# Feed-forward block: finer ordering of the seven-product output chunks, the weight-sum loads, and scratch space for the final normalisation

A Trainium2 kernel in Tile, reviewed for correctness before it was run.

## The reference

~~~python
import jax, jax.numpy as jnp
from jax import lax
import numpy as np
D_MODEL = 1024
BATCH = 1
SEQ = 512
DEPTH = 2
DEC_BATCH = 8
DEC_SEQ = 16
PAST_LEN = 512
CHUNK = 64
LEFT_CHUNKS = 8
BAND_LEFT = LEFT_CHUNKS * CHUNK
BAND = BAND_LEFT + CHUNK
N_HEADS = 16
HEAD_DIM = D_MODEL // N_HEADS
CONV_WIDTH = 31
CONV_HIST = CONV_WIDTH - 1
FFN_HIDDEN = -(-8 * D_MODEL // (3 * 256)) * 256
REL_CLIP = 128
N_REL = 2 * REL_CLIP + 1
N_A_LAYERS = DEPTH // 2
N_B_LAYERS = DEPTH - N_A_LAYERS
EPS = 1e-6
NEG_INF = -1e30
kernel_name = "yoco_conformer_chunk_band_attention_stream_step"
def rms_norm(x, g):
    xf = x.astype(jnp.float32)
    y = xf * lax.rsqrt(jnp.mean(xf * xf, axis=-1, keepdims=True) + EPS)
    return (y * g.astype(jnp.float32)).astype(x.dtype)
def layer_norm(x, g, b):
    xf = x.astype(jnp.float32)
    mu = jnp.mean(xf, axis=-1, keepdims=True)
    var = jnp.mean(jnp.square(xf - mu), axis=-1, keepdims=True)
    y = (xf - mu) * lax.rsqrt(var + EPS)
    return (y * g.astype(jnp.float32) + b.astype(jnp.float32)).astype(x.dtype)
def swiglu_ffn(h, g, w_in, w_out):
    a, b = jnp.split(rms_norm(h, g) @ w_in, 2, axis=-1)
    return h + (jax.nn.silu(a) * b) @ w_out
def conv_module(h, hist, g, w_pw1, b_pw1, w_dw, b_dw, ln_g, ln_b, w_pw2, b_pw2):
    a, gate = jnp.split(rms_norm(h, g) @ w_pw1 + b_pw1, 2, axis=-1)
    glu = a * jax.nn.sigmoid(gate)
    full = jnp.concatenate([hist.astype(glu.dtype), glu], axis=1)
    y = lax.conv_general_dilated(
        full, w_dw[:, None, :].astype(full.dtype), window_strides=(1,), padding="VALID",
        dimension_numbers=("NWC", "WIO", "NWC"), feature_group_count=D_MODEL) + b_dw
    y = jax.nn.silu(layer_norm(y, ln_g, ln_b))
    return h + y @ w_pw2 + b_pw2, full[:, -CONV_HIST:]
def rel_bias_band(table, n_q, n_k, left):
    dist = jnp.arange(n_q)[:, None] + left - jnp.arange(n_k)[None, :]
    idx = jnp.clip(dist, -REL_CLIP, REL_CLIP) + REL_CLIP
    return table[:, idx].astype(jnp.float32)
def band_attention_prompt(q, k, v, table):
    B, T, H, Dh = q.shape
    nc = T // CHUNK
    scale = HEAD_DIM ** -0.5
    pad = ((0, 0), (BAND_LEFT, 0), (0, 0), (0, 0))
    kp = jnp.pad(k, pad)
    vp = jnp.pad(v, pad)
    bias = rel_bias_band(table, CHUNK, BAND, BAND_LEFT)
    q_chunks = q.reshape(B, nc, CHUNK, H, Dh).transpose(1, 0, 2, 3, 4)
    def one_chunk(args):
        c, q_blk = args
        start = c * CHUNK
        k_blk = lax.dynamic_slice_in_dim(kp, start, BAND, axis=1)
        v_blk = lax.dynamic_slice_in_dim(vp, start, BAND, axis=1)
        s = jnp.einsum("bqhd,bkhd->bhqk", q_blk, k_blk).astype(jnp.float32) * scale + bias
        valid = (start - BAND_LEFT + jnp.arange(BAND)) >= 0
        s = jnp.where(valid[None, None, None, :], s, NEG_INF)
        p = jax.nn.softmax(s, axis=-1).astype(v_blk.dtype)
        return jnp.einsum("bhqk,bkhd->bqhd", p, v_blk)
    out = lax.map(one_chunk, (jnp.arange(nc), q_chunks))
    return out.transpose(1, 0, 2, 3, 4).reshape(B, T, H * Dh)
def band_attention_sample(q, k_all, v_all, table):
    B, S, H, Dh = q.shape
    W = k_all.shape[1] - S
    scale = HEAD_DIM ** -0.5
    bias = rel_bias_band(table, S, W + S, W)
    s = jnp.einsum("bqhd,bkhd->bhqk", q, k_all).astype(jnp.float32) * scale + bias
    p = jax.nn.softmax(s, axis=-1).astype(v_all.dtype)
    return jnp.einsum("bhqk,bkhd->bqhd", p, v_all).reshape(B, S, H * Dh)
def run_trunk(x, conv_hist, past_k, past_v,
              norm_conv, w_pw1, b_pw1, w_dw, b_dw, ln_g, ln_b, w_pw2, b_pw2,
              norm_kv, w_kv, norm_attn, w_q, w_o, rel_bias,
              norm_ffn, w_ffn_in, w_ffn_out, norm_final):
    B, T, _ = x.shape
    h = x
    new_hist = []
    k = v = None
    for l in range(DEPTH):
        if l < N_A_LAYERS:
            h, st = conv_module(h, conv_hist[l], norm_conv[l], w_pw1[l], b_pw1[l], w_dw[l],
                                b_dw[l], ln_g[l], ln_b[l], w_pw2[l], b_pw2[l])
            new_hist.append(st)
        else:
            if l == N_A_LAYERS:
                k, v = jnp.split(rms_norm(h, norm_kv) @ w_kv, 2, axis=-1)
                k = k.reshape(B, T, N_HEADS, HEAD_DIM)
                v = v.reshape(B, T, N_HEADS, HEAD_DIM)
            j = l - N_A_LAYERS
            q = (rms_norm(h, norm_attn[j]) @ w_q[j]).reshape(B, T, N_HEADS, HEAD_DIM)
            if past_k is None:
                o = band_attention_prompt(q, k, v, rel_bias[j])
            else:
                o = band_attention_sample(q, jnp.concatenate([past_k.astype(k.dtype), k], axis=1),
                                          jnp.concatenate([past_v.astype(v.dtype), v], axis=1),
                                          rel_bias[j])
            h = h + o @ w_o[j]
        h = swiglu_ffn(h, norm_ffn[l], w_ffn_in[l], w_ffn_out[l])
    return rms_norm(h, norm_final), jnp.stack(new_hist, axis=0), k, v
def setup_inputs(seed: int = 0) -> dict:
    key = jax.random.key(seed)
    ks = jax.random.split(key, 32)
    D, F, HD = D_MODEL, FFN_HIDDEN, N_HEADS * HEAD_DIM
    cache_rows = min(BAND_LEFT, PAST_LEN)
    def nrm(k, shape, scale):
        return jax.random.normal(k, shape, jnp.float32) * scale
    return {
        "x_prompt": nrm(ks[0], (BATCH, SEQ, D), 1.0),
        "x_sample": nrm(ks[1], (DEC_BATCH, DEC_SEQ, D), 1.0),
        "cache_conv": nrm(ks[2], (N_A_LAYERS, DEC_BATCH, CONV_HIST, D), 0.5),
        "cache_k": nrm(ks[3], (DEC_BATCH, cache_rows, N_HEADS, HEAD_DIM), 1.0),
        "cache_v": nrm(ks[4], (DEC_BATCH, cache_rows, N_HEADS, HEAD_DIM), 1.0),
        "norm_conv": 1.0 + nrm(ks[5], (N_A_LAYERS, D), 0.01),
        "w_pw1": nrm(ks[6], (N_A_LAYERS, D, 2 * D), D ** -0.5),
        "b_pw1": nrm(ks[7], (N_A_LAYERS, 2 * D), 0.01),
        "w_dw": nrm(ks[8], (N_A_LAYERS, CONV_WIDTH, D), CONV_WIDTH ** -0.5),
        "b_dw": nrm(ks[9], (N_A_LAYERS, D), 0.01),
        "ln_g": 1.0 + nrm(ks[10], (N_A_LAYERS, D), 0.01),
        "ln_b": nrm(ks[11], (N_A_LAYERS, D), 0.01),
        "w_pw2": nrm(ks[12], (N_A_LAYERS, D, D), D ** -0.5),
        "b_pw2": nrm(ks[13], (N_A_LAYERS, D), 0.01),
        "norm_kv": 1.0 + nrm(ks[14], (D,), 0.01),
        "w_kv": nrm(ks[15], (D, 2 * HD), D ** -0.5),
        "norm_attn": 1.0 + nrm(ks[16], (N_B_LAYERS, D), 0.01),
        "w_q": nrm(ks[17], (N_B_LAYERS, D, HD), D ** -0.5),
        "w_o": nrm(ks[18], (N_B_LAYERS, HD, D), HD ** -0.5),
        "rel_bias": nrm(ks[19], (N_B_LAYERS, N_HEADS, N_REL), 0.2),
        "norm_ffn": 1.0 + nrm(ks[20], (DEPTH, D), 0.01),
        "w_ffn_in": nrm(ks[21], (DEPTH, D, 2 * F), D ** -0.5),
        "w_ffn_out": nrm(ks[22], (DEPTH, F, D), F ** -0.5),
        "norm_final": 1.0 + nrm(ks[23], (D,), 0.01),
    }
def reference(x_prompt, x_sample, cache_conv, cache_k, cache_v,
              norm_conv, w_pw1, b_pw1, w_dw, b_dw, ln_g, ln_b, w_pw2, b_pw2,
              norm_kv, w_kv, norm_attn, w_q, w_o, rel_bias,
              norm_ffn, w_ffn_in, w_ffn_out, norm_final):
    weights = (norm_conv, w_pw1, b_pw1, w_dw, b_dw, ln_g, ln_b, w_pw2, b_pw2,
               norm_kv, w_kv, norm_attn, w_q, w_o, rel_bias,
               norm_ffn, w_ffn_in, w_ffn_out, norm_final)
    B, T, _ = x_prompt.shape
    zero_hist = jnp.zeros((N_A_LAYERS, B, CONV_HIST, D_MODEL), x_prompt.dtype)
    y_prompt, conv_prompt, k_full, v_full = run_trunk(x_prompt, zero_hist, None, None, *weights)
    keep = min(BAND_LEFT, T)
    k_prompt = k_full[:, T - keep:]
    v_prompt = v_full[:, T - keep:]
    y_sample, conv_sample, k_sample, v_sample = run_trunk(x_sample, cache_conv, cache_k, cache_v, *weights)
    return (y_prompt, y_sample, conv_prompt, conv_sample, k_prompt, v_prompt, k_sample, v_sample)
_drawn_inputs = setup_inputs
def setup_inputs(seed=0):
    import zlib
    import numpy as np
    out = dict(_drawn_inputs(seed))
    spreads = {}
    factors = {'norm_conv': 5.064,
     'b_pw1': 5.259,
     'b_dw': 3.99,
     'ln_g': 7.641,
     'ln_b': 7.876,
     'b_pw2': 4.632,
     'norm_kv': 23.48,
     'norm_attn': 33.34,
     'rel_bias': 10.666,
     'norm_ffn': 6.19,
     'norm_final': 33.823,
     'cache_k': 4.098,
     'cache_v': 8.0}
    for name, (base, spread) in spreads.items():
        noise = np.random.default_rng([zlib.crc32(name.encode()), seed]).standard_normal(out[name].shape)
        drawn = base * np.exp(spread * noise) if base else spread * noise
        out[name] = __import__('jax').numpy.asarray(drawn.astype(out[name].dtype))
    for name, factor in factors.items():
        out[name] = (out[name] * factor).astype(out[name].dtype)
    return out
~~~

## The kernel before

This version passed the check below.

Parts that the change does not touch are left out, as marked.

~~~python
from contextlib import ExitStack
import concourse.bass as bass
import concourse.tile as tile
from concourse import mybir
from concourse._compat import with_exitstack
from concourse.masks import make_identity
F32 = mybir.dt.float32
F32R = mybir.dt.float32r
I32 = mybir.dt.int32
AF = mybir.ActivationFunctionType
ALU = mybir.AluOpType
PSUM = bass.MemoryType.PSUM
P = 128
D = 1024
KT = D // P
F = 2816
FT = F // P
H = 16
NP = H // 2
DH = 64
T = 512
NB = 8
SB = 16
W = 31
HIST = W - 1
SEG = HIST + SB
NSC = NB * SEG
NPC = HIST + T + 2
RELW = 384
NT = T + NB * SB
EPS = 1e-6
NEG = -1e30
GR = ((0, 256), (256, 384))
GS = ((0, 320), (320, 320))
FP = (8, 4)
HP = 2000
CUT, LCUT, SQCUT = 8, (5, 5), (1, 8)
PO = {2: 0, 4: 1}
# ... lines 39 to 41 left out
SQ = 'aaaaaaaa'
C01 = 4
NB1 = 2
CVT = 4
HA = T + NB * SB - 320 - NB * SB
NXA, NXB = NB * SEG + HIST + HA, HIST + 320
SSQ = 'avavavav'
SCUT = 8
CB, QB, KB = 8, 1, 1
NSTD = 3
NH = NT // 2
X11, X21, XT2, XT1, XT3, XT4, X22 = range(7)
NCH, CW = 3, 6
HIX = {X11: 0, X21: 1, XT1: 2, XT2: 3, XT3: 4, X22: 5, XT4: 6}
QORD = "50 a0 10 a1 20 51 11 60 30 21 70 61 31 40 52 71 12 22 41 62 32 53 72 13 23 42 63 33"
BO = "a0 s0 a1 s1 b0 b1 t0 p0 c0 t1 c1"
BL = "a0 s0 o2 a1 o2 s1 o2 t0 o2 b0 b1 o2 c0 t1 o2 c1 o2 p0 o2"
SSQ1 = 'ppapappp'
LNO = ((0, 1, 4, 5, 6, 2, 3, 7), (0, 1, 4, 2, 3, 5, 6, 7))
PLAN = ("a0 y x1 b0 b1 q0 dp1s0 c2 ds1p2 D3 C4 S3 q3 ds2 C5 E6 S4 A4 F6 B4 E7 S5 A5 F7 S6 A6 S7 "
        "A7 n0 B5 L7 B6 B7 s0 n1 w0 w1")
V_NCONV, V_BPW1, V_BDW, V_LNG, V_LNB, V_BPW2 = 0, 8, 24, 32, 40, 48
V_NKV, V_NATT, V_NFFN, V_NFIN, V_N = 56, 64, 72, 88, 96
V_DW, V_DW4, V_NDW = 0, KT * W, KT * W + KT * 32
@with_exitstack
def tile_trunk(ctx, tc, xT, vecs, hist, w_pw1, w_pw2, w_in0, w_out0, w_os0, w_in1, w_out1, w_os1,
               w_kq, w_v, w_o, rel, kc, vc, y_out, convp_out, convs_out, k_out, v_out):
    nc = tc.nc
    cst = ctx.enter_context(tc.tile_pool(name="cst", bufs=1))
    wp = ctx.enter_context(tc.tile_pool(name="wp", bufs=2))
    early = tps = ExitStack()
    xp = early.enter_context(tc.tile_pool(name="xp", bufs=1))
    w2 = early.enter_context(tc.tile_pool(name="w2", bufs=2, space=PSUM))
    uid = [0]
    gr = list(GS)
    tw = [320]
    sqt = ["sq", "acc", 1]
    mm = tps.enter_context(tc.tile_pool(name="mm0", bufs=4, space=PSUM))
    tp = tps.enter_context(tc.tile_pool(name="tp0", bufs=2))
# ... lines 81 to 83 left out
    def mmt(n=512):
        return mm.tile([P, n], F32, tag="mm", name=nm("mm"))
    def w2t():
        return w2.tile([P, 1024], F32, tag="w2", name=nm("w2"))
    h = cst.tile([P, KT, NT], F32, name="h", tag="h")
    def load_x(g):
        g0, n = gr[g]
        for k in range(0, KT, 4):
            nc.sync.dma_start(h[:, k:k + 4, g0:g0 + n], xT[g][:, k:k + 4, :])
    load_x(0)
    vec = cst.tile([P, V_N], F32, name="vec", tag="vec")
    nc.scalar.dma_start(vec, vecs[:, 0:V_N])
    ident = cst.tile([P, P], F32, name="ident", tag="ident")
    make_identity(nc, ident)
    mhalf = cst.tile([P, 4], F32, name="mhalf", tag="mhalf")
    nc.gpsimd.memset(mhalf, -0.5)
    onec = cst.tile([P, 1], F32, name="onec", tag="onec")
    nc.gpsimd.memset(onec, 1.0 / D)
    hb1 = cst.tile([P, 2 * KT], F32, name="hb1", tag="hb1")
# ... lines 103 to 106 left out
    def wsplit(src, k, n, parts=1, pool=0, cuts=1, gains=None):
        raw = wp.tile([P, 2048], F32, tag="raw", name=nm("raw"))
        hi = wp.tile([P, 2048], F32R, tag="whi", name=nm("whi"))
        lo = wp.tile([P, 2048], F32R, tag="wlo", name=nm("wlo"))
# ... lines 111 to 138 left out
    def new_xs(g):
        n = gr[g][1]
        return (xp.tile([P, KT, n], F32R, tag=f"xh{g}", name=nm("xh")),
                xp.tile([P, KT, n], F32R, tag=f"xl{g}", name=nm("xl")))
    def mm3(ps, wts, xs):
        last = len(wts) - 1
        for i, ((wh, wl), (xh, xl)) in enumerate(zip(wts, xs)):
# ... lines 146 to 148 left out
    def square(s, n, eng="a", q=None):
        if q is None:
            q = tp.tile([P, tw[0]], F32, tag=sqt[0], name=nm("sq"))
# ... lines 152 to 159 left out
    def colmean(st, pieces, n, cut, tag, eng=nc.gpsimd, accp=None):
# ... lines 161 to 163 left out
        for s in pieces[:cut]:
# ... lines 165 to 167 left out
            if acc is None:
                acc = accp or tp.tile([P, tw[0]], F32, tag=sqt[1], name=nm("acc"), bufs=sqt[2])
            eng.tensor_tensor(out=acc[:, :n], in0=prev, in1=s(), op=ALU.add)
            prev = acc[:, :n]
        if prev is not None:
            srcs.append(lambda: prev)
        srcs += pieces[cut:]
        w = len(srcs)
        for k, f in enumerate(srcs):
            s = f()
            for t, a in enumerate(tiles(n)):
                nc.tensor.matmul(st[:, 512 + t * w + k:513 + t * w + k], s[:, a:a + P],
                                 onec, start=True, stop=True)
        r = tp.tile([P, 4], F32, tag=tag, name=nm(tag))
        if w > 1:
            nc.vector.tensor_reduce(out=r[:, :nt],
                                    in_=st[:, 512:512 + nt * w].rearrange("p (t k) -> p t k", k=w),
                                    op=ALU.add, axis=mybir.AxisListType.X)
            return r, r[:, :nt]
        return r, st[:, 512:512 + nt]
    def spread(st, r, n):
        for t, a in enumerate(tiles(n)):
            nc.tensor.matmul(st[:, a:a + P], r[:, t:t + 1].to_broadcast([P, P]), ident,
                             start=True, stop=True)
        return st[:, :n]
    def rsqrt(y, v):
        u = tp.tile([P, 4], F32, tag="rsu", name=nm("rsu"))[:, :y.shape[-1]]
# ... lines 195 to 200 left out
            nc.vector.scalar_tensor_tensor(out=y, in0=u, scalar=1.5, in1=y, op0=ALU.add,
                                           op1=ALU.mult)
    def rstd_bc(pieces, n, engs=SQ, cut=CUT, r2=None, eng=nc.gpsimd, newton=False,
                accp=None, sqs=None):
        st = w2t()
        nt = len(tiles(n))
        r, v = colmean(st, [lambda s=s, e=e, i=i: square(s, n, e, sqs if sqs is None else sqs[:, i, :])
                         for i, (s, e) in enumerate(zip(pieces, engs))], n,
                       cut, "rst", eng, accp)
        nc.vector.tensor_scalar(out=r[:, :nt], in0=v, scalar1=EPS, scalar2=None,
                                op0=ALU.add)
        if r2 is None:
            r2 = tp.tile([P, 4], F32, tag="rst2", name=nm("rst2"))
        if newton:
            rsqrt(r2[:, :nt], r[:, :nt])
        else:
            nc.gpsimd.tensor_tensor(out=r2[:, :nt], in0=r[:, :nt], in1=mhalf[:, :nt], op=ALU.pow)
        return spread(st, r2, n), r2
    def hp(g, k):
        g0, n = gr[g]
        return h[:, k, g0:g0 + n]
    def rms(g, gain, engs=SQ, cut=CUT, eng=nc.gpsimd, hold=None):
        n = gr[g][1]
        bc, _ = rstd_bc([hp(g, k) for k in range(KT)], n, engs, cut, None, eng,
                        accp=hold and hold())
        xh, xl = new_xs(g)
        for k in range(KT):
            t = hold() if hold and k < 2 else tp.tile([P, tw[0]], F32, tag="n1", name=nm("n1"),
                                                       bufs=NB1)
            nc.vector.scalar_tensor_tensor(out=t[:, :n], in0=hp(g, k), scalar=col(gain, k),
                                           in1=bc, op0=ALU.mult, op1=ALU.mult)
            xsplit(t[:, :n], xh[:, k, :], xl[:, k, :])
        return xh, xl, None, None
    def rms_late(g, gain, engs=SQ, cut=CUT):
        n = gr[g][1]
        xh, xl = new_xs(g)
        for k in range(KT):
            src = hp(g, k)
            if gain is not None:
                t = tp.tile([P, tw[0]], F32, tag="n1", name=nm("n1"), bufs=NB1)
                nc.vector.tensor_scalar(out=t[:, :n], in0=src, scalar1=col(gain, k),
                                        scalar2=None, op0=ALU.mult)
                src = t[:, :n]
            xsplit(src, xh[:, k, :], xl[:, k, :])
        rt = cst.tile([P, 4], F32, tag=f"rt{g}", name=nm("rt"))
        with tc.high_priority(offset=HP):
            bc, _ = rstd_bc([hp(g, k) for k in range(KT)], n, engs, cut, rt,
                            nc.vector if g else nc.gpsimd)
        b = xp.tile([P, n], F32, tag=f"bc{g}", name=nm("bc"))
        nc.scalar.activation(out=b, in_=bc, func=AF.Copy)
        return xh, xl, b, rt
    def xk(x, ks):
        return [(x[0][:, k, :], x[1][:, k, :]) for k in ks]
    def ffn(l, w_in, w_out, w_os, tail, hf):
        nonlocal w2, mm, tp
        def fpool(name, bufs, **kw):
            return hf.enter_context(tc.tile_pool(name=f"{name}{l}", bufs=bufs, reuse_waits="tile",
                                                 **kw))
        xo = fpool("xo", 1)
        XH, XL = [None] * 7, [None] * 7
        def new_x(i):
            for t, v in ("H", XH), ("L", XL):
                v[i] = xo.tile([P, 4, NH], F32R, name=nm(f"X{t}{i}"), tag=f"X{t}{i}")
# ... lines 264 to 270 left out
        hpf = hs.enter_context(tc.tile_pool(name="hpf", bufs=1, reuse_waits="tile"))
# ... lines 272 to 274 left out
        def two(i, dt=F32R):
            return hpf.tile([P, 2, NH], dt, tag=f"d{i}", name=nm("hid"))
        def one(i, dt=F32R):
            return hpf.tile([P, NH], dt, tag=f"o{i}", name=nm("hid"))
# ... lines 279 to 284 left out
        def wraw():
            return wp.tile([P, 2048], F32, tag="raw", name=nm("raw"))
        wbig = [[wp.tile([P, 2048], F32R, tag="w" + t, name=nm("w" + t)) for t in ("hi", "lo")]
                for _ in range(2)]
        slots = [(wx.tile([P, 512], F32R, tag=f"shi{i}", name=nm("shi"), bufs=1),
                  wx.tile([P, 512], F32R, tag=f"slo{i}", name=nm("slo"), bufs=1), 0)
# ... lines 291 to 293 left out
        def slot():
            turn[0] += 1
            hi, lo, o = slots[(turn[0] - 1) % len(slots)]
            return (hi, lo), o
        def w_std(src, small):
            raw = wraw()
            if small:
                ws = [slot() for _ in range(3)]
                ws.append(([two(i).rearrange("p a n -> p (a n)") for i in (12, 13)], 0))
            else:
                ws = [slot() for _ in range(4)]
            for i in range(0, 2048, 1024):
                nc.sync.dma_start(raw[:, i:i + 1024], src[:, i:i + 1024])
                with tc.high_priority(offset=HP):
                    n = 512 if small else 1024
                    for j in range(i, i + 1024, n):
                        cut(*ws[j // 512], raw[:, j:j + n])
            return ws[1], ws[0], ws[2], ws[3]
        def w_seven(src, out=False):
            n = src.shape[-1] // 4
            raw, ws = wraw(), {}
            s1 = wx.tile([P, 512], F32, tag="s1", name=nm("s1"))[:, :n]
            nc.sync.dma_start(s1, src[:, 2 * n:3 * n])
            nc.sync.dma_start(raw[:, :4 * n], src)
            a12, a11, a21, a22 = (raw[:, n * i:n * i + n] for i in range(4))
            with tc.high_priority(offset=HP):
                nc.gpsimd.dma_start(s1, src[:, 3 * n:4 * n], accum_op=add)
                for x in ((XT1, X11, X21, XT2, X22, XT3, XT4) if out else
                          (X11, X21, XT2, XT1, XT3, XT4, X22)):
                    if x == XT2:
                        nc.vector.tensor_tensor(out=a21, in0=a11, in1=a21, op=add)
                        nc.vector.tensor_tensor(out=a11, in0=s1, in1=a11, op=add)
                    elif x == X22:
                        nc.vector.tensor_tensor(out=a12, in0=a12, in1=a11, op=add)
                    ws[x] = slot()
                    cut(*ws[x], {XT1: s1, X11: a11, X21: a12, XT2: a11, X22: a12, XT3: a21,
                                 XT4: a22}[x])
            return ws
        def product(pt, w, xs, first, o=0):
            (hi, lo), o0 = w
            for k, (xh, xl) in enumerate(xs):
                c = slice(o0 + k * P, o0 + k * P + P)
                for i, (wt, v) in enumerate(((hi[:, c], xh), (lo[:, c], xh), (hi[:, c], xl))):
                    nc.tensor.matmul(pt, wt, v, start=(first and k == i == 0),
                                     stop=(k == len(xs) - 1 and i == 2), skip_group_check=True)
        def xproduct(pt, w, x, first):
            product(pt, w, [(XH[x][:, k, :], XL[x][:, k, :]) for k in range(4)], first)
        def keep(tag, pt):
            t = tp.tile([P, NH], F32, tag=tag, name=nm(tag))
            with tc.high_priority(offset=HP):
                nc.scalar.activation(out=t, in_=pt, func=AF.Copy)
            return t
        def plus(t, pt):
            with tc.high_priority(offset=HP):
                nc.vector.tensor_tensor(out=t, in0=pt, in1=t, op=add)
        def silu(t, src):
            with tc.high_priority(offset=HP):
                nc.scalar.activation(out=t, in_=src, func=AF.Silu)
        def std(ws, half, sink):
            pa, pb = mmt()[:, :NH], mmt()[:, :NH]
            for k, x in enumerate(((X11, X21), (XT4, X22))[half]):
                xproduct(pa, ws[k], x, k == 0)
                xproduct(pb, ws[2 + k], x, k == 0)
            t = tp.tile([P, NH], F32, tag="t1", name=nm("t1"))
            silu(t, pa)
            sink(half, t, pb)
        def gate(out, a, b, neg):
# ... lines 361 to 366 left out
        def plain(hid):
            def sink(half, a, b):
                with tc.high_priority(offset=HP):
                    gate(a, a, b, True)
                    put(*[x[:, half, :] for x in hid], a)
            return sink
        def combined(HH, HL, kp, second, held, neg, early=None):
            def own(c, src):
                for H_, j in ((HH, 2 * HIX[c]), (HL, 2 * HIX[c] + 1)):
                    if kp == 0:
                        t = two(j)
# ... lines 378 to 381 left out
            def sink(half, a, b):
                if early is not None and half == 0:
                    t = early
                else:
                    tag = f"B{half}{int(second)}"
                    t = tp.tile([P, NH], F32, tag=tag, name=nm(tag), bufs=1)
                with tc.high_priority(offset=HP):
                    gate(t, a, b, neg)
                    if half == 0:
# ... lines 391 to 396 left out
                    else:
                        t1, b21, b12 = held
                        minus(t1, t1, t)
                        own(XT2, t1)
                        own(X22, t)
                        nc.vector.tensor_tensor(out=b12, in0=t, in1=b12, op=sub)
                        own(XT3, b12)
                        minus(b21, t1, b21)
                        own(XT4, b21)
            return sink
        def seven(src, sink, before):
            ws = w_seven(src)
            pa, pb = mmt()[:, :NH], mmt()[:, :NH]
            xproduct(pa, ws[X11], X11, True)
            t1 = keep("t1", pa)
            before(0)
            xproduct(pb, ws[X21], X21, True)
            plus(t1, pb)
            silu(t1, t1)
            before(1)
            xproduct(pa, ws[XT2], XT2, False)
            t2 = keep("t2", pa)
            pe = mmt()[:, :NH]
            xproduct(pe, ws[XT1], XT1, True)
            xproduct(pa, ws[XT3], XT3, False)
            t3 = keep("t3", pa)
            plus(t3, pe)
            def after(i):
                if i == 0:
                    xproduct(pa, ws[XT4], XT4, False)
                    sink(0, t1, pa)
                else:
                    xproduct(pe, ws[X22], X22, False)
                    plus(t2, pe)
                    silu(t2, t2)
                    sink(1, t2, t3)
            return after
        def out_chunk(c, HH, HL, after):
            ws, pts = {}, {}
            prod = {5: ("e", XT1, True, 1, 1), 1: ("a", X11, True, 0, 0),
                    2: ("b", X21, True, 0, 0), 6: ("a", XT2, False, 1, 0),
                    3: ("e", X22, False, 1, 0), 7: ("a", XT3, False, 1, 1),
                    4: ("a", XT4, False, 0, 1)}
            def go(i, u):
                if u not in ws:
                    o = (4 * c + u) * 12 * P
                    ws[u] = w_seven(w_os[:, o:o + 12 * P], True)
                b, x, first, half, row = prod[i]
                if first:
                    pts[b, u] = mmt()[:, :NH]
                pt = pts[b, u]
                product(pt, ws[u][x], list(zip(HH[x], HL[x])), first)
                hv = h[:, 2 * u + row, half * NH:half * NH + NH]
                with tc.high_priority(offset=HP):
                    nc.vector.tensor_tensor(out=hv, in0=hv, in1=pt, op=sub if row else add)
            for t in QORD.split():
                if t[0] == "a":
                    after(int(t[1]))
                else:
                    go(int(t[0]), int(t[1]))
            return lambda i: go((7, 4)[i], 3)
        def stats(half):
            bc, _ = rstd_bc([h[:, k, half * NH:half * NH + NH] for k in range(KT)], NH, SQ, 6, None,
                            (nc.gpsimd, nc.vector)[half], half == 1)
            nc.scalar.activation(out=bcw[half], in_=bc, func=AF.Copy)
        def xnorm(t, half, k0):
            for k in range(4):
                nc.vector.scalar_tensor_tensor(out=t[k],
                                               in0=h[:, k0 + k, half * NH:half * NH + NH],
                                               scalar=col(V_NFFN + l * KT, k0 + k),
                                               in1=bcw[half], op0=mult, op1=mult)
        def xput(x, t):
            for k in range(4):
                put(XH[x][:, k, :], XL[x][:, k, :], t[k])
        def xsub(out, a, b, neg=False):
            for k in range(4):
                if neg:
# ... lines 474 to 480 left out
        b11 = one(6, F32)
        with tc.high_priority(offset=HP):
            stats(0)
            xnorm(x11, 0, 0)
# ... lines 485 to 487 left out
        HH, HL = {}, {}
        helds = [[None] * 3, [None] * 3]
        sinks = [combined(HH, HL, jj // 2, jj % 2, helds[jj // 2], False,
                          b11 if jj == 2 else None)
                 for jj in range(NSTD)]
# ... lines 493 to 514 left out
        with tc.high_priority(offset=HP):
            xput(XT4, x21)
        def idle(i):
            pass
        after = idle
        for c in range(NCH):
            for jj in range(NSTD if c == 0 else 0, CW):
                if jj % 2 == 0:
                    held = [None] * 3
                if jj == NSTD and c == 0:
                    held = helds[1]
                after = seven(w_in[CW * c + jj], combined(HH, HL, jj // 2, jj % 2, held, True),
                              after)
            after = out_chunk(c, HH, HL, after)
            HH, HL = {}, {}
        hids = [(two(2 * jj), two(2 * jj + 1)) for jj in range(FT - NCH * CW)]
        for jj, hid in enumerate(hids):
            after = seven(w_in[NCH * CW + jj], plain(hid), after)
        after(0)
        after(1)
        done = []
        for m0 in (0, 4):
            raw, w = wraw(), wbig[m0 // 4]
            nc.sync.dma_start(raw.rearrange("p (m c) -> p m c", m=4),
                              w_out[m0:m0 + 4].rearrange("m p c -> p m c"))
            with tc.high_priority(offset=HP):
                for o in range(0, 2048, 1024):
                    cut(w, o, raw[:, o:o + 1024])
            done += [(m0 + i, [(w[0][:, b:b + P], w[1][:, b:b + P])
                               for b in range(512 * i, 512 * i + 512, P)]) for i in range(4)]
        for g0, n in tail:
            for m, w in done:
                pt = mmt()
                mm3(pt[:, :n], w, [[x.rearrange("p a n -> p (a n)")[:, g0:g0 + n] for x in t]
                                   for t in hids])
                with tc.high_priority(offset=HP):
                    nc.vector.tensor_tensor(out=h[:, m, g0:g0 + n], in0=pt[:, :n],
                                            in1=h[:, m, g0:g0 + n], op=add)
        hs.close()
    cv = early
    cp = cv.enter_context(tc.tile_pool(name="cp", bufs=1))
    dr = cv.enter_context(tc.tile_pool(name="dr", bufs=2, space=bass.MemoryType.DRAM))
    dwv = cp.tile([P, V_NDW], F32, name="dwv", tag="dwv")
    def load_hist(c0, c1):
        nc.sync.dma_start(gs[:, c0:c1], hist[:, c0:c1])
    def dcol(i):
        return dwv[:, i:i + 1]
    gall = cp.tile([P, KT, NSC + NPC], F32, name="gall", tag="gall")
    gs = gall[:, :, 0:NSC].rearrange("p k (s w) -> p k s w", w=SEG)
    gp = gall[:, :, NSC:]
    nc.gpsimd.memset(gp[:, :, 0:HIST], 0.0)
    nc.gpsimd.memset(gp[:, :, HIST + T:], 0.0)
    i4 = cst.tile([P, 32], F32, name="i4", tag="i4")
    nc.gpsimd.tensor_tensor(out=i4, in0=ident[:, 0:32], in1=ident[:, 32:64], op=ALU.add)
    for b in range(2, 4):
        nc.gpsimd.tensor_tensor(out=i4, in0=i4, in1=ident[:, 32 * b:32 * b + 32], op=ALU.add)
    y = [cp.tile([P, KT, NH], F32, name=f"y{g}", tag=f"y{g}") for g in range(2)]
    w00 = wsplit(w_pw1[0], 16, P, cuts=4, pool=PL1[0])
    with tc.high_priority(offset=2 * HP):
        xs = [rms(0, V_NCONV, SSQ, SCUT, nc.vector), None]
    load_hist(0, 2)
    w01 = wsplit(w_pw1[1], 16, P, cuts=C01, pool=PL1[1])
    nc.scalar.dma_start(dwv, vecs[:, V_N:])
    def w4t():
        return cp.tile([P, 1024], F32, tag="w4", name=nm("w4"), bufs=3)
    def glu(c, g, wh, wl, mid=None):
        glu_(c, g, wh, wl, mid)
        if g == 0:
            nc.sync.dma_start(convs_out[:, c], gs[:, c])
    def glu_(c, g, wh, wl, mid):
        n = gr[g][1]
        ps = []
        for ab in range(2):
            pt = mmt()
            mm3(pt[:, :n], [(wh[:, (ab * 8 + k) * P:(ab * 8 + k + 1) * P],
                             wl[:, (ab * 8 + k) * P:(ab * 8 + k + 1) * P]) for k in range(KT)],
                xk(xs[g], range(KT)))
            ps.append(pt[:, :n])
            if mid and ab == 0:
                mid()
        with tc.high_priority(offset=HP):
            t = tp.tile([P, tw[0]], F32, tag="t1", name=nm("t1"))
            nc.scalar.activation(out=t[:, :n], in_=ps[1], func=AF.Tanh, scale=0.5,
                                 bias=hb1[:, KT + c:KT + c + 1])
            a = tp.tile([P, tw[0]], F32, tag="t2", name=nm("t2"))
# ... lines 600 to 611 left out
    def to_y(c, o, n, src, **kw):
        for g in range(2):
            u, v = max(o, g * NH), min(o + n, g * NH + NH)
            if u < v:
                nc.scalar.activation(out=y[g][:, c, u - g * NH:v - g * NH], in_=src[:, u - o:v - o],
                                     **kw)
    def taps(c, part, j):
        if part:
            return gp[:, c, j:j + T]
# ... lines 621 to 638 left out
    def conv_pool(c):
        acc = cp.tile([P, T], F32, tag="ca", name=nm("ca"))
        for j in range(W):
            wj = dcol(V_DW + c * W + j)
            pr = acc if j == 0 else cp.tile([P, T], F32, tag="cvt", name=nm("cvt"), bufs=CVT)
# ... lines 644 to 655 left out
    def conv_shift(c, tag, c0, n, late=False):
        nt = NXA if tag == "a" else NXB
        sc = dr.tile([P, nt], F32, tag="s" + tag, name=nm("s" + tag), bufs=3)[:, 0:n]
        nc.sync.dma_start(sc, gall[:, c, c0:c0 + n])
        return (lambda: conv_read(sc, tag, n, nt)) if late else conv_read(sc, tag, n, nt)
    def conv_read(sc, tag, n, nt):
        x4 = cp.tile([P, 4, nt], F32, tag="x" + tag, name=nm("x" + tag), bufs=2)
        for s in range(4):
            nc.sync.dma_start(x4[32 * s:32 * s + 32, :, 0:n - s],
                              sc[:, s:n].rearrange("(q p) w -> p q w", q=4))
        return x4
    def conv_pe(c, part):
        w4, xa, xb = x4s[c]
        pt = mmt()
        n = {"S": NB * SB, "A": HA, "B": NH}[part]
        for tg in range(8):
            r = 96 if tg == 7 else P
            for q in range(4):
                if part == "S":
                    mv = xa[0:r, q, 0:NSC].rearrange("p (s w) -> p s w", w=SEG)
                    mv = mv[:, :, 4 * tg:4 * tg + SB]
                elif part == "A":
                    mv = xa[0:r, q, NSC + 4 * tg:NSC + 4 * tg + n]
                else:
                    mv = xb[0:r, q, 4 * tg:4 * tg + n]
                nc.tensor.matmul(pt[32 * q:32 * q + 32, 0:n], w4[0:r, 4 * tg + q, :], mv,
                                 start=(tg == 0), stop=(tg == 7))
        o = {"S": 0, "A": NB * SB, "B": NH}[part]
        to_y(c, o, n, pt, func=AF.Identity, bias=col(V_BDW, c))
    def conv_ln(g):
        n = gr[g][1]
        mu = w2t()
        order = LNO[g]
        r, v = colmean(mu, [lambda c=c: y[g][:, c, :] for c in order], n, LCUT[g], "mst")
        if v is not r:
            nc.vector.tensor_copy(r[:, :len(tiles(n))], v)
        spread(mu, r, n)
        for c in order:
            nc.vector.tensor_tensor(out=y[g][:, c, :], in0=y[g][:, c, :], in1=mu[:, :n],
                                    op=ALU.subtract)
        sq = xp.tile([P, KT, n], F32, tag="xl1", name=nm("sql"))
        bc, _ = rstd_bc([y[g][:, c, :] for c in order], n, SQ, SQCUT[g], sqs=sq)
        z = new_xs(g)
        with tc.high_priority(offset=HP * (1 - g)):
            for c in range(KT):
                yc = y[g][:, c, :]
                nc.vector.tensor_tensor(out=yc, in0=yc, in1=bc, op=ALU.mult)
                s = cp.tile([P, T], F32, tag="cvt", name=nm("cvt"), bufs=CVT)[:, :n]
                nc.scalar.activation(out=s, in_=yc, func=AF.Silu, scale=col(V_LNG, c),
# ... lines 705 to 707 left out
    def pw2(g, z):
        n = gr[g][1]
        for m2 in M2[g]:
# ... lines 711 to 715 left out
            for i in range(2):
                m = 2 * m2 + i
                pt = mmt()
                mm3(pt[:, :n], [(wh[:, (i * 8 + k) * P:(i * 8 + k + 1) * P],
                                 wl[:, (i * 8 + k) * P:(i * 8 + k + 1) * P]) for k in range(KT)],
                    xk(z, range(KT)))
                nc.vector.scalar_tensor_tensor(out=hp(g, m), in0=pt[:, :n], scalar=col(V_BPW2, m),
                                               in1=hp(g, m), op0=ALU.add, op1=ALU.add)
    zs, pws, x4s = {}, {0: w00, 1: w01}, {}
    def step(op, arg):
        c = int(arg[-1]) if arg else 0
        if op == "a":
            glu(c, 0, *pws[c])
        elif op == "b":
            glu(c, 1, *pws[c])
        elif op == "c":
            w = pws.get(c) or wsplit(w_pw1[c], 16, P, pool=PL1[c])
            pws[c + 1] = wsplit(w_pw1[c + 1], 16, P)
            load_hist(c, c + 1)
# ... lines 735 to 781 left out
    op_ = early.enter_context(tc.tile_pool(name="op", bufs=1, reuse_waits="tile"))
    xp = early.enter_context(tc.tile_pool(name="xp1", bufs=1, reuse_waits="tile"))
    w2 = early.enter_context(tc.tile_pool(name="w2c", bufs=2, space=PSUM, reuse_waits="tile"))
    mm = tps.enter_context(tc.tile_pool(name="mm3", bufs=4, space=PSUM, reuse_waits="tile"))
    tp = tps.enter_context(tc.tile_pool(name="tp2", bufs=2, reuse_waits="tile"))
# ... lines 787 to 789 left out
    am = at.enter_context(tc.tile_pool(name="am", bufs=2, space=PSUM))
    mm = at.enter_context(tc.tile_pool(name="mm1", bufs=2, space=PSUM))
    def amt():
        return am.tile([P, 512], F32, tag="am", name=nm("am"))
    sp = at.enter_context(tc.tile_pool(name="sp", bufs=2))
    ap = at.enter_context(tc.tile_pool(name="ap", bufs=1))
    qbd = []
    for i in range(2):
        q = ap.tile([P, NB, 2, SB], F32, name=f"qbd{i}", tag=f"qbd{i}")
        nc.gpsimd.memset(q, 0.0)
        qbd.append(q)
    t256 = cst.tile([P, H], F32, name="t256", tag="t256")
    L = P * RELW
    nc.sync.dma_start(t256, bass.AP(tensor=rel.tensor, offset=rel.offset, ap=[[0, P], [L, H]]))
    BP = ap.tile([P, 2, 512], F32, name="BP", tag="BP")
    nc.gpsimd.memset(BP[:, :, 0:256], 0.0)
    BS = ap.tile([P, 576], F32, name="BS", tag="BS")
    nc.gpsimd.memset(BS[:, 0:384], 0.0)
    nc.gpsimd.memset(BS[:, 512:576], NEG)
    ts_ = cst.tile([P, NP], F32, name="t256s", tag="t256s")
# ... lines 810 to 815 left out
    def bias_load(p):
# ... lines 817 to 825 left out
        bt = ap.tile([P, 160], F32, tag="bt", name=nm("bt"), bufs=1)
# ... lines 827 to 840 left out
    GKQ = [((2 * k + t) * P, (2 * k + t + 1) * P, col(base, k))
           for t, base in enumerate((V_NKV, V_NATT)) for k in range(KT)]
    GV = [(k * 256, (k + 1) * 256, col(V_NKV, k)) for k in range(KT)]
    SOFF = {3: 0, 2: 512, 0: 896, 1: 1024}
    POFF = (0, 512, 1024, 896)
    def softmax_rows(S, mx, sm, tiles):
        k = len(tiles)
        nb = ap.tile([P, 4], F32, tag="nb", name=nm("nb"), bufs=3)
# ... lines 849 to 853 left out
        rs = ap.tile([P, 4], F32, tag="rs", name=nm("rs"), bufs=3)
# ... lines 855 to 861 left out
    def proj_kq(p):
        wh, wl = wsplit(w_kq[p], 16, P, gains=GKQ)
        kt = op_.tile([P, NT], F32, tag="kt", name=nm("kt"), bufs=2)
        qt = op_.tile([P, NT], F32, tag="qt", name=nm("qt"), bufs=QB)
# ... lines 866 to 882 left out
    def proj_v(r):
        wh, wl = wsplit(w_v[r], 8, 256, gains=GV)
        VT = ap.tile([P, 5, 256], F32, tag="vt", name=nm("vt"), bufs=2)
# ... lines 886 to 914 left out
    ORD = (3, 2, 0, 1)
    def head_a(p, hh):
        kt, qt = kts[p], qts[p]
        r = slice(hh * DH, hh * DH + DH)
        S = sp.tile([P, 1280], F32, tag="S", name=nm("S"))
        mx = ap.tile([P, 4], F32, tag="mx", name=nm("mx"), bufs=3)
        sm = ap.tile([P, 4], F32, tag="sm", name=nm("sm"), bufs=3)
# ... lines 922 to 924 left out
        KK = ap.tile([P, 512], F32R, tag="KK", name=nm("KK"), bufs=KB)
        KL = ap.tile([P, 512], F32R, tag="KL", name=nm("KL"), bufs=KB)
        QQ = ap.tile([P, 512], F32R, tag="QQ", name=nm("QQ"), bufs=KB)
# ... lines 928 to 955 left out
    def head_b(S):
        PT = sp.tile([P, 1280], F32, tag="PT", name=nm("PT"))
# ... lines 958 to 972 left out
    def pair_c(p, PTs):
        VT = vts[p // 2]
# ... lines 975 to 984 left out
    def samp_a(p, u, st):
        qb, kt = qbd[p % 2], kts[p]
        cache = []
        for src in (kc[p, u], vc[p, u].rearrange("p b k d -> p b (k d)")):
            for i in range(2):
                t = ap.tile([P, 2, 512], F32, tag="cache", name=nm("cache"), bufs=CB)
                nc.sync.dma_start(t, src[:, 2 * i:2 * i + 2, :])
                cache.append(t)
        KC, VC = cache[:2], cache[2:]
# ... lines 994 to 1000 left out
        S = ap.tile([P, 576], F32, tag="Ss", name=nm("Ss"), bufs=2)
        mx = ap.tile([P, 4], F32, tag="mx", name=nm("mx"), bufs=3)
        sm = ap.tile([P, 4], F32, tag="sm", name=nm("sm"), bufs=3)
# ... lines 1004 to 1006 left out
    def samp_b(u, S):
# ... lines 1008 to 1013 left out
        PT = ap.tile([P, 640], F32, tag="PTs", name=nm("PTs"), bufs=1)
# ... lines 1015 to 1017 left out
    def samp_c(p, u, PT, rs, VC):
        v0 = 64 * u
        VT = vts[p // 2]
# ... lines 1021 to 1032 left out
        os_ = ap.tile([P, P], F32, tag="os", name=nm("os"), bufs=1)
# ... lines 1034 to 1057 left out
    for p in range(NP):
        bias_load(p)
        if p < NP - 1:
            oT[p] = (op_.tile([P, NT], F32R, tag="ohi", name=nm("ohi"), bufs=3),
                     op_.tile([P, NT], F32R, tag="olo", name=nm("olo"), bufs=3))
        else:
            oT[p] = (op_.tile([P, NT], F32, tag="kt", name=nm("ohi"), bufs=2).bitcast(F32R),
                     op_.tile([P, NT], F32, tag="qt", name=nm("olo"), bufs=QB).bitcast(F32R))
        ha, sa, pt, ps = {}, {}, {}, {}
        for op in (BL if p == NP - 1 else BO).split():
            i = int(op[1])
            if op[0] == "a":
                ha[i] = head_a(p, i)
# ... lines 1071 to 1078 left out
            elif op[0] == "o":
                if fill is None:
                    fill = halves(i)
                with tc.issue_after(step_end[0]):
                    next(fill)
            else:
                pair_c(p, (pt[0], pt[1]))
        if p + 1 < NP:
            run(proj_kq(p + 1))
        if p % 2 == 1 and p + 1 < NP:
            run(proj_v(p // 2 + 1))
        if p in PO:
            proj_o(PO[p])
    next(fill, None)
    for _ in halves(3):
        pass
    at.close()
    early.close()
    hf = ExitStack()
    ffn(1, w_in1, w_out1, w_os1, ((256, 384), (0, 256)), hf)
    tw[0] = 384
    sqt[:] = "sq", "acc", 1
    tp = hf.enter_context(tc.tile_pool(name="tp3", bufs=2, reuse_waits="tile"))
    bcs = {}
    with tc.high_priority(offset=HP):
        for g in (1, 0):
            bcs[g], _ = rstd_bc([hp(g, k) for k in range(KT)], GR[g][1], SQ, KT, None, nc.vector)
            if g == 1:
                b1 = tp.tile([P, 384], F32, tag="n1", name="b1", bufs=1)
                nc.scalar.activation(out=b1, in_=bcs[1], func=AF.Copy)
    for g in (1, 0):
        g0, n = GR[g]
        for k in range(KT):
            if k < FP[g]:
                nc.vector.scalar_tensor_tensor(out=hp(g, k), in0=hp(g, k), scalar=col(V_NFIN, k),
                                               in1=bcs[g], op0=ALU.mult, op1=ALU.mult)
            else:
                nc.scalar.activation(out=hp(g, k), in_=hp(g, k), func=AF.Copy,
                                     scale=col(V_NFIN, k))
                nc.gpsimd.tensor_tensor(out=hp(g, k), in0=hp(g, k), in1=b1, op=ALU.mult)
            if k % 2:
                nc.sync.dma_start(y_out[:, k - 1:k + 1, g0:g0 + n], h[:, k - 1:k + 1, g0:g0 + n])
    hf.close()
def kernel(**inputs):
    import numpy as np
    import concourse.bacc as bacc
    from concourse.bass_utils import run_bass_kernel_spmd
    a = {k: np.asarray(v) for k, v in inputs.items()}
    def feat(x):
        return x.T.reshape(KT, P, -1).transpose(1, 0, 2)
    def mtiles(w, k):
        return w.reshape(k, P, -1, P).transpose(2, 1, 0, 3)
    xs = feat(a["x_sample"].reshape(NB * SB, D))
    xp = feat(a["x_prompt"].reshape(T, D))
    xT = np.concatenate([xs, xp], axis=2)
    def vcol(v):
        return v.reshape(-1, P).T
# ... lines 1136 to 1176 left out
    ai = {k: nc.dram_tensor("in_" + k, v.shape, mybir.dt.from_np(v.dtype),
                            kind="ExternalInput").ap() for k, v in ins.items()}
    ao = {k: nc.dram_tensor("out_" + k, s, F32, kind="ExternalOutput").ap()
# ... lines 1180 to 1202 left out
~~~

## The change

The change keeps the tensor engine busy at the seam between a feed-forward chunk's last hidden products and its output products. `QORD` can now split a product over its contraction tiles, and `tc.issue_after` holds the matmuls to that written order. In `w_seven` the load that the accumulating DMA adds to moves to the GpSimd queue under high priority. The final normalisation drops its own `tp3` pool and keeps its squares, accumulator and broadcast copy in the feed-forward's idle `XH` tiles.

~~~diff
--- before.py
+++ after.py
@@ -1,5 +1,5 @@
-from contextlib import ExitStack
+from contextlib import ExitStack, nullcontext
 import concourse.bass as bass
 import concourse.tile as tile
 from concourse import mybir
 from concourse._compat import with_exitstack
@@ -52,9 +52,10 @@
 NH = NT // 2
 X11, X21, XT2, XT1, XT3, XT4, X22 = range(7)
 NCH, CW = 3, 6
 HIX = {X11: 0, X21: 1, XT1: 2, XT2: 3, XT3: 4, X22: 5, XT4: 6}
-QORD = "50 a0 10 a1 20 51 11 60 30 21 70 61 31 40 52 71 12 22 41 62 32 53 72 13 23 42 63 33"
+QORD = """50' a0 a1 10' 50" 10" 20 60' 30' 51' 60" 30" 51" 70 11 21 40 61 31 52 71 12 22 41 62 32 53 72
+          13 23 42 63 33"""
 BO = "a0 s0 a1 s1 b0 b1 t0 p0 c0 t1 c1"
 BL = "a0 s0 o2 a1 o2 s1 o2 t0 o2 b0 b1 o2 c0 t1 o2 c1 o2 p0 o2"
 SSQ1 = 'ppapappp'
 LNO = ((0, 1, 4, 5, 6, 2, 3, 7), (0, 1, 4, 2, 3, 5, 6, 7))
@@ -203,9 +204,9 @@
     def rstd_bc(pieces, n, engs=SQ, cut=CUT, r2=None, eng=nc.gpsimd, newton=False,
                 accp=None, sqs=None):
         st = w2t()
         nt = len(tiles(n))
-        r, v = colmean(st, [lambda s=s, e=e, i=i: square(s, n, e, sqs if sqs is None else sqs[:, i, :])
+        r, v = colmean(st, [lambda s=s, e=e, i=i: square(s, n, e, sqs and sqs[i])
                          for i, (s, e) in enumerate(zip(pieces, engs))], n,
                        cut, "rst", eng, accp)
         nc.vector.tensor_scalar(out=r[:, :nt], in0=v, scalar1=EPS, scalar2=None,
                                 op0=ALU.add)
@@ -312,12 +313,12 @@
         def w_seven(src, out=False):
             n = src.shape[-1] // 4
             raw, ws = wraw(), {}
             s1 = wx.tile([P, 512], F32, tag="s1", name=nm("s1"))[:, :n]
-            nc.sync.dma_start(s1, src[:, 2 * n:3 * n])
             nc.sync.dma_start(raw[:, :4 * n], src)
             a12, a11, a21, a22 = (raw[:, n * i:n * i + n] for i in range(4))
             with tc.high_priority(offset=HP):
+                nc.gpsimd.dma_start(s1, src[:, 2 * n:3 * n])
                 nc.gpsimd.dma_start(s1, src[:, 3 * n:4 * n], accum_op=add)
                 for x in ((XT1, X11, X21, XT2, X22, XT3, XT4) if out else
                           (X11, X21, XT2, XT1, XT3, XT4, X22)):
                     if x == XT2:
@@ -328,17 +329,20 @@
                     ws[x] = slot()
                     cut(*ws[x], {XT1: s1, X11: a11, X21: a12, XT2: a11, X22: a12, XT3: a21,
                                  XT4: a22}[x])
             return ws
-        def product(pt, w, xs, first, o=0):
+        def product(pt, w, xs, first, ks=None):
             (hi, lo), o0 = w
-            for k, (xh, xl) in enumerate(xs):
+            n = len(xs)
+            for k in ks or range(n):
+                xh, xl = xs[k]
                 c = slice(o0 + k * P, o0 + k * P + P)
                 for i, (wt, v) in enumerate(((hi[:, c], xh), (lo[:, c], xh), (hi[:, c], xl))):
-                    nc.tensor.matmul(pt, wt, v, start=(first and k == i == 0),
-                                     stop=(k == len(xs) - 1 and i == 2), skip_group_check=True)
+                    last = nc.tensor.matmul(pt, wt, v, start=(first and k == i == 0),
+                                            stop=(k == n - 1 and i == 2), skip_group_check=True)
+            return last
         def xproduct(pt, w, x, first):
-            product(pt, w, [(XH[x][:, k, :], XL[x][:, k, :]) for k in range(4)], first)
+            return product(pt, w, [(XH[x][:, k, :], XL[x][:, k, :]) for k in range(4)], first)
         def keep(tag, pt):
             t = tp.tile([P, NH], F32, tag=tag, name=nm(tag))
             with tc.high_priority(offset=HP):
                 nc.scalar.activation(out=t, in_=pt, func=AF.Copy)
@@ -422,40 +426,48 @@
             t3 = keep("t3", pa)
             plus(t3, pe)
             def after(i):
                 if i == 0:
-                    xproduct(pa, ws[XT4], XT4, False)
+                    last = xproduct(pa, ws[XT4], XT4, False)
                     sink(0, t1, pa)
                 else:
-                    xproduct(pe, ws[X22], X22, False)
+                    last = xproduct(pe, ws[X22], X22, False)
                     plus(t2, pe)
                     silu(t2, t2)
                     sink(1, t2, t3)
+                return last
             return after
         def out_chunk(c, HH, HL, after):
             ws, pts = {}, {}
             prod = {5: ("e", XT1, True, 1, 1), 1: ("a", X11, True, 0, 0),
                     2: ("b", X21, True, 0, 0), 6: ("a", XT2, False, 1, 0),
                     3: ("e", X22, False, 1, 0), 7: ("a", XT3, False, 1, 1),
                     4: ("a", XT4, False, 0, 1)}
-            def go(i, u):
+            def go(i, u, part):
                 if u not in ws:
                     o = (4 * c + u) * 12 * P
                     ws[u] = w_seven(w_os[:, o:o + 12 * P], True)
                 b, x, first, half, row = prod[i]
-                if first:
+                if first and part != '"':
                     pts[b, u] = mmt()[:, :NH]
                 pt = pts[b, u]
-                product(pt, ws[u][x], list(zip(HH[x], HL[x])), first)
+                with tc.issue_after(last[0]) if last else nullcontext():
+                    ins = product(pt, ws[u][x], list(zip(HH[x], HL[x])), first,
+                                  {"": None, "'": (0, 1), '"': (2,)}[part])
+                last[:] = [ins.ins]
+                if part == "'":
+                    return
                 hv = h[:, 2 * u + row, half * NH:half * NH + NH]
                 with tc.high_priority(offset=HP):
                     nc.vector.tensor_tensor(out=hv, in0=hv, in1=pt, op=sub if row else add)
+            last = []
             for t in QORD.split():
                 if t[0] == "a":
-                    after(int(t[1]))
+                    with tc.issue_after(last[0]):
+                        last[:] = [after(int(t[1])).ins]
                 else:
-                    go(int(t[0]), int(t[1]))
-            return lambda i: go((7, 4)[i], 3)
+                    go(int(t[0]), int(t[1]), t[2:])
+            return lambda i: go((7, 4)[i], 3, "")
         def stats(half):
             bc, _ = rstd_bc([h[:, k, half * NH:half * NH + NH] for k in range(KT)], NH, SQ, 6, None,
                             (nc.gpsimd, nc.vector)[half], half == 1)
             nc.scalar.activation(out=bcw[half], in_=bc, func=AF.Copy)
@@ -550,8 +562,12 @@
                 with tc.high_priority(offset=HP):
                     nc.vector.tensor_tensor(out=h[:, m, g0:g0 + n], in0=pt[:, :n],
                                             in1=h[:, m, g0:g0 + n], op=add)
         hs.close()
+        def spare(i):
+            t = xo.tile([P, 4, NH], F32, name=nm("spare"), tag=f"XH{i}")
+            return t.rearrange("p a n -> p (a n)")
+        return spare
     cv = early
     cp = cv.enter_context(tc.tile_pool(name="cp", bufs=1))
     dr = cv.enter_context(tc.tile_pool(name="dr", bufs=2, space=bass.MemoryType.DRAM))
     dwv = cp.tile([P, V_NDW], F32, name="dwv", tag="dwv")
@@ -693,9 +709,10 @@
         for c in order:
             nc.vector.tensor_tensor(out=y[g][:, c, :], in0=y[g][:, c, :], in1=mu[:, :n],
                                     op=ALU.subtract)
         sq = xp.tile([P, KT, n], F32, tag="xl1", name=nm("sql"))
-        bc, _ = rstd_bc([y[g][:, c, :] for c in order], n, SQ, SQCUT[g], sqs=sq)
+        bc, _ = rstd_bc([y[g][:, c, :] for c in order], n, SQ, SQCUT[g],
+                        sqs=[sq[:, i, :] for i in range(KT)])
         z = new_xs(g)
         with tc.high_priority(offset=HP * (1 - g)):
             for c in range(KT):
                 yc = y[g][:, c, :]
@@ -1094,18 +1111,19 @@
         pass
     at.close()
     early.close()
     hf = ExitStack()
-    ffn(1, w_in1, w_out1, w_os1, ((256, 384), (0, 256)), hf)
-    tw[0] = 384
-    sqt[:] = "sq", "acc", 1
-    tp = hf.enter_context(tc.tile_pool(name="tp3", bufs=2, reuse_waits="tile"))
+    spare = ffn(1, w_in1, w_out1, w_os1, ((256, 384), (0, 256)), hf)
     bcs = {}
     with tc.high_priority(offset=HP):
         for g in (1, 0):
-            bcs[g], _ = rstd_bc([hp(g, k) for k in range(KT)], GR[g][1], SQ, KT, None, nc.vector)
+            n, (t0, t1, t2, t3) = GR[g][1], ([spare(i) for i in range(4)] if g else
+                                             [spare(i) for i in (4, 5, 6)] + [None])
+            sqs = [t[:, n * i:n * i + n] for t in (t0, t1, t2) for i in range(3)]
+            bcs[g], _ = rstd_bc([hp(g, k) for k in range(KT)], n, SQ, KT, None, nc.vector,
+                                accp=sqs[8], sqs=sqs)
             if g == 1:
-                b1 = tp.tile([P, 384], F32, tag="n1", name="b1", bufs=1)
+                b1 = t3[:, 0:384]
                 nc.scalar.activation(out=b1, in_=bcs[1], func=AF.Copy)
     for g in (1, 0):
         g0, n = GR[g]
         for k in range(KT):
~~~

## The check

The check is the build for the chip, then a run in the instruction-level simulator with its race detector on. The run must end, and the outputs must be finite and agree with the reference within bounds. The ways it can end:

A. it passes
B. a data race: two accesses to the same memory (SBUF, PSUM or DRAM) that nothing orders, a PSUM bank conflict among them
C. a semaphore race: a wait that different increments can meet, or an increment or clear that is not ordered with a wait and can change what the wait sees
D. deadlock or hang: instructions wait on each other for ever, whether the build finds the cycle, the simulator stops, or the run times out
E. NaN or inf turns up in an output or on the way
F. wrong values: finite, but they differ from the reference by more than the check allows
G. a read of memory that was never written or still holds another tile's data, or an access out of bounds
H. the build refuses the kernel: no space, an operand or instruction that the hardware rules do not allow, or a check of the builder such as low-precision accumulation
I. the chip stops the program with an error

## The review, before the run

**Split products.** Here `CW` is 6, so `HH[x]` holds three contraction tiles and `w_os` gives n = 384 = 3·128. `'` covers k = 0, 1 and `"` covers k = 2.
- `start` fires only at `first and k == i == 0`, so only in the `'` or whole form. `stop` fires at k = 2.
- `pts` is allocated unless `part != '"'` is false, so `50"`, `10"` and `51"` find their tile.
- Expanding `QORD`, every u from 0 to 2 has all of 5, 1, 2, 6, 3, 7, 4. For u = 3 the returned lambda supplies 7 and 4.
- Bank a runs 1, 6, 7, 4 and bank e runs 5, 3. Each `"` precedes the next product on its bank (`10"` before `60'`, `50"` before `30'`, `60"` before `70`). The vector read of the partial sum therefore sees the same value as before, and Tile orders the next matmul behind that read.

**Operands ready.** `50'` needs XT1 and `10'` needs X11. Both come from the first hidden tile of each pair, whose sinks were already traced. X21 needs `a0`; XT2, X22, XT3 and XT4 need `a1`. Both now come early, before `20` and `60'`.

**PSUM slots.** Live `mm` tiles in code order:
- pa, pe, e0 make 3; after `a0 a1` 1 remains.
- `10'` makes 2, `20` peaks at 3, `51'` makes 3, and `30"` drops it to 2.
- `11` makes 3, `21` peaks at 4, and `40` and `31` bring it down to 1.
- From `52` on the order is the old one, peaking at 4.

The old order also peaked at 4. Slots are granted in code order and each `issue_after` edge points to an earlier instruction, so no cycle appears as long as the pool has slots for that peak of four. Each accumulation has its own bank, so interleaved groups do not clear each other's written-bits.

**Weight ring.** `slot()` reuses fixed tiles, so a read traced after the ring wraps would return wrong weights.
- At `51'` the reads still owed to u = 0 are XT2, X22, XT3 and XT4, as at the old `51`.
- At `52` only 71 and 41 are owed. At `53` only 72 and 42.

The distances are unchanged.

**Loads of s1.** A plain load and an accumulate now leave from the same queue. The Trainium skill's DMA page says a shared queue does not order a dependent DMA; a completion wait is needed. Tile tracks the write-after-write on `s1` and must emit that wait. The same-queue dependence in `conv_shift` and `conv_read`, both on `nc.sync`, already passes. Neither s1 DMA casts, and a plain load is legal on GpSimd.

**issue_after plumbing.** `product` always runs at least one matmul, so `last` is bound. `go` runs before any `a` token, so `last[0]` exists there. The `after` passed to `out_chunk` always comes from `seven`, and it now returns a matmul. The lambda's None result is ignored by `before`.

**Final normalisation.** A spare tile is 4·320 = 1280 columns. Three slices of 384 take 1152, so three tiles give 9: eight squares and `sqs[8]` for the accumulator. `b1` takes 384 columns of the fourth. For g = 0, n = 256 also fits, and no tag is shared with g = 1.
- Each slice is written before it is read.
- Tag `XH{i}` has one slot, so the first write waits for the last reader of `XH[i]`.
- F32 on a tag used for F32R already occurs in `conv_ln` (`tag="xl1"`).
- `sqs and sqs[i]` works for None and for lists, and `conv_ln` now passes a list.

**Least trusted place.** With `tp3` gone, `rst` and `rst2` come from the `tp` that `ffn` set, after `hs.close()`. If that pool lived in `hs`, the build would refuse. The `fpool` helper enters pools on `hf`, and `w2` from `ffn` was already used after the close, so `tp` very likely sits beside it. `stats` already uses those [P, 4] tags there, so nothing grows. The second doubt is the GpSimd-to-GpSimd wait on `s1`.

Numerics: the products, signs and summation orders are unchanged.

A 81%, B 4%, C 1%, D 4%, E 1%, F 3%, G 2%, H 4%, I 0%.

Forecast: A.

## The result

The version passed the check. It also gave the right result on a Trainium2 chip.

## An earlier try

An earlier version of this change read memory that it had not written, or went out of bounds:

~~~text
RuntimeError: Attempt to read data for psum tensor mm_448_3814 (id: 96) accessed memory that's potentially conflicting with
  - mm_430_3650 (line 86, id: 92)
~~~

From that version to this one:

~~~diff
--- before.py
+++ after.py
@@ -47,20 +47,20 @@
 NXA, NXB = NB * SEG + HIST + HA, HIST + 320
 SSQ = 'avavavav'
 SCUT = 8
 CB, QB, KB = 8, 1, 1
 NSTD = 3
 NH = NT // 2
 X11, X21, XT2, XT1, XT3, XT4, X22 = range(7)
 NCH, CW = 3, 6
 HIX = {X11: 0, X21: 1, XT1: 2, XT2: 3, XT3: 4, X22: 5, XT4: 6}
-QORD = """50' 10' a0 50" 10" a1 20 60' 30' 51' 11' 60" 30" 51" 11" 70 21 61 40 31 52 71 12 22 41 62
-          32 53 72 13 23 42 63 33"""
+QORD = """50' a0 a1 10' 50" 10" 20 60' 30' 51' 60" 30" 51" 70 11 21 40 61 31 52 71 12 22 41 62 32 53 72
+          13 23 42 63 33"""
 BO = "a0 s0 a1 s1 b0 b1 t0 p0 c0 t1 c1"
 BL = "a0 s0 o2 a1 o2 s1 o2 t0 o2 b0 b1 o2 c0 t1 o2 c1 o2 p0 o2"
 SSQ1 = 'ppapappp'
 LNO = ((0, 1, 4, 5, 6, 2, 3, 7), (0, 1, 4, 2, 3, 5, 6, 7))
 PLAN = ("a0 y x1 b0 b1 q0 dp1s0 c2 ds1p2 D3 C4 S3 q3 ds2 C5 E6 S4 A4 F6 B4 E7 S5 A5 F7 S6 A6 S7 "
         "A7 n0 B5 L7 B6 B7 s0 n1 w0 w1")
 V_NCONV, V_BPW1, V_BDW, V_LNG, V_LNB, V_BPW2 = 0, 8, 24, 32, 40, 48
 V_NKV, V_NATT, V_NFFN, V_NFIN, V_N = 56, 64, 72, 88, 96
 V_DW, V_DW4, V_NDW = 0, KT * W, KT * W + KT * 32
@@ -441,19 +441,19 @@
             prod = {5: ("e", XT1, True, 1, 1), 1: ("a", X11, True, 0, 0),
                     2: ("b", X21, True, 0, 0), 6: ("a", XT2, False, 1, 0),
                     3: ("e", X22, False, 1, 0), 7: ("a", XT3, False, 1, 1),
                     4: ("a", XT4, False, 0, 1)}
             def go(i, u, part):
                 if u not in ws:
                     o = (4 * c + u) * 12 * P
                     ws[u] = w_seven(w_os[:, o:o + 12 * P], True)
                 b, x, first, half, row = prod[i]
-                if first:
+                if first and part != '"':
                     pts[b, u] = mmt()[:, :NH]
                 pt = pts[b, u]
                 with tc.issue_after(last[0]) if last else nullcontext():
                     ins = product(pt, ws[u][x], list(zip(HH[x], HL[x])), first,
                                   {"": None, "'": (0, 1), '"': (2,)}[part])
                 last[:] = [ins.ins]
                 if part == "'":
                     return
                 hv = h[:, 2 * u + row, half * NH:half * NH + NH]
~~~

## Which parts matter

Each of these was run through the same check:

- the change without its part at lines 697 to 1107 (from `bc, _ = rstd_bc([y[g][:, c, :] for c in order], n, SQ, SQCUT[g], sqs=s`) of the kernel before: was refused by the build ("AssertionError: activation partition size mismatch: AP[0] has 8 partitions, AP[1] has 128 partitions /   line 208, in rstd_bc: r, v = colmean(st, [lambda s=s, e=e, i=i: square(s, n, e, sqs and sqs[i]) /   line 167, in colmean: prev = s()")

## Why

The version passed the check and was right on a Trainium2 chip. The riskiest places, in order:

**One PSUM tile per split product.** `50'` multiplies contraction tiles 0 and 1, and `50"` adds tile 2. Both must use one bank, and the line `if first and part != '"':` sees to it. `50'` calls `mmt()`, and `50"` finds the same tile through `pt = pts[b, u]`. `start` is set only where `first and k == i == 0`, so the `"` half always accumulates.

The earlier try had `if first:` instead. Each `"` half of a first product (`50"`, `10"`, `51"`, `11"` in its order) then took a fresh tile. Its matmuls ran with `start` false on a bank that an earlier tile had used. The simulator stopped with "Attempt to read data for psum tensor mm_448_3814 (id: 96) accessed memory that's potentially conflicting with" an older `mm` tile. Had that been let through, the sum over tiles 0 and 1 would have been lost and stale data possibly added.

The earlier try also had another `QORD`, so two things changed together. The message fits the guard. By count, the earlier order with the guard right also stays within four `mm` tiles; that combination was not run. The message does not say which token, or which instruction of it, made the read.

**Partial sums read in mid-bank.** `go` adds `pt` to `h`, or subtracts it, after each completed product, and the next product accumulates onto the same bank. Bank a runs 1, 6, 7, 4 and bank e runs 5, 3. The string finishes `10"` before `60'`, `50"` before `30'` and `60"` before `70`. With `60'` ahead of `10"`, the read after `10"` would already hold part of XT2's product. The early `return` for `'` keeps a half product from being added twice.

**Slots.** At `50'` the live tiles are pa, pe and e0. `a0` and `a1` bring that to one. `20` reaches three and `21` four. The old order, which passed, also peaks at four; the line that gives the `bufs` of the pool `ffn` uses is not printed. Every `issue_after(last[0])` points to a matmul traced earlier, so the edges follow code order.

**The two s1 loads.** The plain load and the `accum_op=add` load now both leave from GpSimd. The Trainium skill's page "DMA: Bandwidth & Descriptors" says a shared queue does not order them and that the second must wait for the first one's completion. Both write the same Tile tile `s1`, so the dependency is tracked. The race detector found nothing, and the chip values were right.

**Scratch in idle `XH` tiles.** A tile has 4·320 = 1280 columns, and three slices of 384 take 1152. Three tiles give nine slices: eight squares and `accp=sqs[8]`; `b1` takes the fourth tile. g = 1 uses tags 0 to 3 and g = 0 uses tags 4 to 6. A new `spare` on a tag waits for the last matmul that reads the old `XH` tile. Pool `xo` is entered on `hf`, which closes only after the outputs are sent.

**The changed helper.** `rstd_bc` now indexes `sqs[i]`, so `conv_ln` must pass a list of slices. With the part at lines 697 to 1107 left out, `sqs[i]` cut the partition axis of a `[P, KT, n]` tile, and the build refused it: "AP[0] has 8 partitions, AP[1] has 128 partitions". That run stopped in the convolution, so it says nothing about the spare tiles.

**Not settled.** No run of this version left out the `issue_after` edges, the split itself or the move of the s1 load. The kernel before has none of the three in its feed-forward block and passed with its own order; whether the new order needs the edges for correctness is not shown.

## On a chip

Little is left open here, since this version also gave the right result on a Trainium2 chip. In general, the skill page "PSUM — Partial Sum Buffer" says the chip gives no error when a matmul without `first_mm` adds onto bits left by an earlier user, so the earlier try's fault could there have been wrong numbers instead of a stop; it was not run on the chip.

## The review in hindsight

The review was right. The step that decided it is "`pts` is allocated unless `part != '"'` is false, so `50"`, `10"` and `51"` find their tile." That is exactly the guard the earlier try lacked. The bank order that follows (`10"` before `60'`, `50"` before `30'`) closes the second way the split could go wrong, and the count of four `mm` tiles, the same peak as the old order that passed, made a deadlock unlikely; the pass settles it.

It also saw that "`conv_ln` now passes a list", which the run with that part left out shows to be necessary.

One small gap: the weight-ring check starts at `51'`. At `50'`, the last hidden tile's XT4 and X22 weights are still unread, because `a0` and `a1` come after the loads for u = 0. The old order had the same opening, so nothing changed, but the review does not say so. Its doubt about `tp` after `hs.close()` was fair, since the line that enters that pool is left out, and the pass settles it.

## What to carry to other kernels

When one accumulation is split into several calls, check that only the first call allocates the PSUM tile and sets `start`, and that every later call finds that same tile. Then list the products per bank in issue order and check that each is complete before its partial sum is read, and that the read is ordered before the next product on that bank begins. When a helper's argument changes from a sliced tile to a list, check every caller: indexing a tile by one integer cuts its partition axis.
